# A change to a kernel

A Trainium2 kernel in raw Bass. Each change is traced through the code before it is run; then its result is given, and at the end why.

## The inputs

From the reference program:

~~~python
D_MODEL = 1024
BATCH = 1
SEQ = 512
DEPTH = 1
D_G = D_MODEL // 4
N_GROUPS = 5
D_MIX = N_GROUPS * D_G
N_SUB = 4
HEAD_DIM = D_G // N_SUB
CONV_A = 3
CONV_D = 31
CHUNK = 128
POOL_WINDOWS = (2, 4, 8, 16)
MEM_LEN = 256
LN_EPS = 1e-5
DEEPNORM_ALPHA = (2.0 * DEPTH) ** 0.25
DEEPNORM_BETA = (8.0 * DEPTH) ** -0.25
SPLIT_SIZES = (D_G, D_G, D_G, D_G, D_G, D_G, D_G, D_G, D_G, D_MIX)
D_IN = sum(SPLIT_SIZES)
SPLIT_OFFSETS = tuple(int(o) for o in np.cumsum(SPLIT_SIZES)[:-1])
DEPTH_2 = 2
N_MIXERS = 2
N_MLSTM = (DEPTH_2 + 1) // 2
N_HGRN = DEPTH_2 // 2
CHUNK_2 = 64
M_HEADS = 8
M_DV = D_MODEL // M_HEADS
M_DQK = M_DV // 2
M_QK = M_HEADS * M_DQK
M_V = M_HEADS * M_DV
M_PROJ = 2 * M_QK + 2 * M_V + 2 * M_HEADS
CONV_K = 4
IGATE_CAP = 15.0
HG_EXPAND = 128
HG_HEADS = D_MODEL // HG_EXPAND
HG_DK = HG_EXPAND
HG_DV = D_MODEL // HG_HEADS
HG_PROJ = 2 * HG_HEADS * HG_DK + 2 * D_MODEL
D_FF = 2816
N_EXPERTS = 8
TOP_K = 2
D_FF_EXPERT = D_FF // 2
EPS = 1e-6
NEG = -1e30
def setup_inputs(seed=0):
    out = dict(first_inputs(seed))
    for name, value in second_inputs(seed + 1).items():
        if name != "x":
            out[name + "_2"] = value
    return out
def setup_inputs(seed=0):
    import zlib
    import numpy as np
    out = dict(_drawn_inputs(seed))
    spreads = {}
    factors = {'mem': 3.363,
     'sg_ln_g': 8.0,
     'sg_ln_b': 8.0,
     'sg_b': 4.582,
     'pool_scale': 3.612,
     'cc_dw_b': 8.0,
     'cc_ln_g': 6.406,
     'cc_ln_b': 6.761,
     'w_kv': 3.581,
     'norm1_w_2': 5.624,
     'norm2_w_2': 3.582,
     'final_norm_w_2': 8.894,
     'm_i_bias_2': 8.0,
     'm_conv_b_2': 55.938,
     'm_norm_w_2': 8.0,
     'h_norm_w_2': 8.0}
    for name, (base, spread) in spreads.items():
        noise = np.random.default_rng([zlib.crc32(name.encode()), seed]).standard_normal(out[name].shape)
        drawn = base * np.exp(spread * noise) if base else spread * noise
        out[name] = __import__('jax').numpy.asarray(drawn.astype(out[name].dtype))
    for name, factor in factors.items():
        out[name] = (out[name] * factor).astype(out[name].dtype)
    return out
~~~

## The kernel

This version passes the check below. Parts that the changes do not touch are left out, as marked.

~~~python
from contextlib import ExitStack
import concourse.bass as bass
from concourse import mybir
F32 = mybir.dt.float32
U32 = mybir.dt.uint32
ALU = mybir.AluOpType
ACT = mybir.ActivationFunctionType
AX = mybir.AxisListType.X
P = 128
S = 512
ST = S // P
D = 1024
KD = D // P
# ... lines 14 to 18 left out
FFE = FF // 2
KF = FF // P
KE = FFE // P
# ... lines 22 to 30 left out
CAPS = (CAP, 192, 160, 160, 144, 128, 128, 128)
# ... lines 32 to 35 left out
PARAMS = [("conv_a", TAPS_A * 2), ("sg_g", 2), ("sg_b", 2), ("pool_s", 2), ("dw_w", TAPS_D * 2), ("dw_b", 2),
          ("cc_g", 2), ("cc_b", 2), ("ln_g", 8), ("ln_b", 8), ("c", 8), ("ada_b", 96), ("norm1", 16),
          ("norm2", 16), ("final", 8), ("m_conv_w", TAPS_M * 8), ("m_conv_b", 8), ("m_norm", 8),
          ("lb", 8), ("h_norm", 8), ("mi_b", 1), ("mf_b", 1)]
CONSTS = [("ident", P), ("tri", P), ("neg", P), ("restart", S), ("pinv", 32), ("pwin", 2), ("eps5", 1),
          ("eps6", 1), ("iota", EXPERTS), ("one", 1), ("before", P), ("first_row", EXPERTS), ("tok_id", ST)]
STREAM = [("kv", 4, KD), ("in", 28, KD), ("out", 8, 10), ("m_in", 24, KD), ("m_out", 8, KD),
          ("ffn_up", 2 * KF, KD), ("ffn_down", 16, KE), ("h_in", 32, KD), ("h_out", 8, KD)]
# ... lines 44 to 63 left out
        self.uses, self.last, self.done = [0] * SLOTS, [0] * SLOTS, 0
# ... lines 65 to 78 left out
def rows(i, n):
    return slice(i * n, (i + 1) * n)
class Chip:
    def __init__(self, nc, ctx):
# ... lines 83 to 93 left out
        self.ones1024 = sb("ones1024", [P, P])
# ... lines 95 to 120 left out
        self.ps = ctx.enter_context(nc.psum_tensor("banks", [P, 8, S], F32))
# ... lines 122 to 129 left out
        self.rms_sq, self.rms_sum, self.rms_stat, self.rms_std, self.rms_inv, self.rms_spread, self.rms_half, \
            self.hn_ready = (self.sem(n) for n in (
                "rms_squared", "rms_summed", "rms_stat", "rms_std", "rms_inverse", "rms_spread", "rms_scaled",
# ... lines 133 to 139 left out
    def p(self, name, i=None, n=1):
        a, b = PCOL[name]
        return self.par[:, a:b] if i is None else self.par[:, a + i:a + i + n]
    def c(self, name):
        a, b = CCOL[name]
        return self.cst[:, a:b]
# ... lines 146 to 169 left out
    def one(b, s, use, block=block):
# ... lines 171 to 188 left out
def by_features(m, act, kt, ready=None):
    def block(bank, w):
        for k in range(kt):
            if ready:
                ready(k)
            last = m.nc.tensor.matmul(bank[:, 0:act.shape[2]], w[:, rows(k, P)], act[:, k, :],
# ... lines 195 to 197 left out
def by_tokens(m, act, kt, tiles):
    def block(bank, w):
        for t in range(tiles):
            for k in range(kt):
                last = m.nc.tensor.matmul(bank[:, rows(t, P)], act[:, k, rows(t, P)], w[:, rows(k, P)],
# ... lines 203 to 205 left out
class Norm:
    def __init__(self, m, v, ones, sq, std, eps, centred, waits=True, bank=4):
# ... lines 208 to 211 left out
        self.v, self.ones, self.sq, self.std, self.eps, self.bank = v, ones, sq, std, eps, bank
# ... lines 213 to 219 left out
    def mean(self, m, pe):
        bank, nt = m.ps[:, self.bank, :], self.n
        for i in range(nt):
            last = m.nc.tensor.matmul(bank, self.ones, self.v[:, i, :], start=(i == 0), stop=(i == nt - 1))
        last.then_inc(m.norm_mean, 1)
    def var(self, m, pe):
        nt = self.n
        pe.wait_ge(m.norm_sq, self.k)
        bank = m.ps[:, self.bank + 1, :]
        for i in range(nt):
            last = m.nc.tensor.matmul(bank, self.ones, self.sq[:, i, :], start=(i == 0), stop=(i == nt - 1))
# ... lines 231 to 234 left out
    def square(self, m, act):
# ... lines 236 to 239 left out
        m.nc.scalar.activation(self.sq, self.v, ACT.Square).then_inc(m.norm_sq, 1)
    def root(self, m, act):
        act.wait_ge(m.norm_var, self.k)
        m.nc.scalar.activation(self.std, m.ps[:, self.bank + 1, :], ACT.Sqrt, bias=self.eps).then_inc(m.norm_std, 1)
    def dve(self, m, dve):
        if self.mean_k:
            self.centre(m, dve)
        self.invert(m, dve)
    def centre(self, m, dve):
        dve.wait_ge(m.norm_mean, self.mean_k)
        mean = m.ps[:, self.bank, :].unsqueeze(1).broadcast_to([P, self.n, S])
        m.nc.vector.tensor_tensor(self.v, self.v, mean, ALU.subtract).then_inc(m.norm_cent, 1)
    def invert(self, m, dve):
        dve.wait_ge(m.norm_std, self.k)
        m.vlink.on(dve)(m.nc.vector.reciprocal(self.std, self.std))
    def spread(self, n=None):
        return self.std.unsqueeze(1).broadcast_to([P, n or self.n, S])
class TokenNorm:
    def __init__(self, m, layer, half, spread=True):
        m.rms += 1
        m.rms_spreads += spread
        self.i, self.base, self.sums = m.rms, (m.rms - 1) * KD, (m.rms - 1) * (KD - 1)
        self.spread_n, self.scaled = m.rms_spreads, (m.rms_spreads - 1) * KD
        self.scale, self.shift = scale_of(m, layer, half), shift_of(m, layer, half)
# ... lines 264 to 269 stand in the diff
        m.nc.scalar.activation(self.acc if k == 0 else self.sq[:, k % 2, :], x, ACT.Square,
                               bias=bias).then_inc(m.rms_sq, 1)
    def add(self, m, pool, k):
        pool.wait_ge(m.rms_sq, self.base + k + 1)
        if k:
            pool.wait_ge(m.rms_sum, self.sums + k)
            m.nc.gpsimd.tensor_tensor(self.acc, self.acc, self.sq[:, k % 2, :], ALU.add).then_inc(m.rms_sum, 1)
        else:
            pool.sem_inc(m.rms_sum, 1)
    def stat(self, m, pe, parts):
# ... lines 280 to 286 stand in the diff
        self.stat(m, pe, [(self.acc, m.rms_sum, self.sums + KD - 1),
# ... lines 288 to 294 stand in the diff
    def spread(self, m, pe):
        pe.wait_ge(m.rms_inv, self.i)
        for t in range(ST):
            last = m.nc.tensor.matmul(m.ps[:, 7, rows(t, P)], self.inv[:, t:t + 1].broadcast_to([P, P]), m.c("ident"),
                                      start=True, stop=True)
        last.then_inc(m.rms_spread, 1)
    def scale_tiles(self, m, dve):
        dve.wait_ge(m.rms_spread, self.spread_n)
        for k in range(KD):
            m.nc.vector.scalar_tensor_tensor(m.HN[:, k, :], m.X[:, k, :], self.scale(k), m.ps[:, 7, :], ALU.mult,
                                             ALU.mult).then_inc(m.rms_half, 1)
    def shift_tiles(self, m, act):
        for k in range(KD):
            act.wait_ge(m.rms_half, self.scaled + k + 1)
            m.nc.scalar.activation(m.HN[:, k, :], m.HN[:, k, :], ACT.Identity,
                                   bias=self.shift(k)).then_inc(m.hn_ready, 1)
    def need(self, m, pe):
        return lambda k: pe.wait_ge(m.hn_ready, self.scaled + k + 1)
def give(eng, ins, sem, count):
    ins.then_inc(sem, 1)
    eng.wait_ge(sem, count)
DA, DGT, XC, XA, BA, CA, V, U, Q, GATE = 0, 2, 4, 6, 8, 10, 12, 14, 16, 18
YA, YB, YC, YD, YE = 0, 2, 4, 6, 8
def stage_setup(m, a):
# ... lines 319 to 323 left out
    with nc.Block() as block:
# ... lines 325 to 347 left out
        def _(dve):
            step = m.vlink.on(dve)
            for t, v in ((m.ones128, 1 / P), (m.ones256, 1 / DG), (m.ones1024, 1 / D), (m.ones, 1.0)):
# ... lines 351 to 371 left out
GROUPS, EARLY_GROUPS = 12 * D // COND, 5
# ... lines 373 to 378 left out
def finish_conditioning(m, step, first, last, sums, scales):
    nc = m.nc
    step(nc.vector.tensor_tensor(m.mod[:, 8 * first:8 * last], sums, m.p("ada_b")[:, 8 * first:8 * last], ALU.add))
# ... lines 382 to 385 left out
def spread_group(m, sums, bank, c):
    for j in range(COND // P):
        last = m.nc.tensor.matmul(m.ps[:, bank, c * 8 + j:c * 8 + j + 1], sums[:, rows(j, P)], m.ones[:, 0:1],
                                  start=True, stop=True)
    return last
def stage_first(m):
    nc, A, W, ps = m.nc, m.A, m.W, m.ps
# ... lines 393 to 395 left out
    sums = [wide(m.HN[:, 0:2, :]), wide(m.HN[:, 2:4, :])]
# ... lines 397 to 406 left out
    norm_v = Norm(m, v, m.ones256[:], A[:, 2:4, :], A[:, 29, :], m.c("eps5"), True, waits=False, bank=2)
    norm_c = Norm(m, conv, m.ones256[:], A[:, 2:4, :], A[:, 29, :], m.c("eps5"), True, waits=False, bank=4)
    stat = lambda h, i: m.small[:, 16 * (h % 2) + 4 * i:16 * (h % 2) + 4 * i + 4]
    mx, nmx, rs, ri = ((lambda h, i=i: stat(h, i)) for i in range(4))
# ... lines 411 to 419 left out
    with nc.Block() as block:
# ... lines 421 to 426 left out
        def _(pool):
# ... lines 428 to 444 left out
            for c in range(1, EARLY_GROUPS):
                if c >= 2:
                    pool.wait_ge(acc_done, c - 1)
                for k in range(KD):
                    n = c * KD + k
                    pool.wait_ge(chunk_in[n % CHUNKS], 16 * (n // CHUNKS + 1))
                    src, total, w = chunk[n % CHUNKS], sums[c % 2], m.cond[:, k:k + 1]
# ... lines 452 to 460 left out
        def _(pe):
# ... lines 462 to 464 left out
            product(m, pe, kv, lambda bank, w: next(turn)(bank, w))
# ... lines 466 to 473 left out
            def spread_sums(c):
                pe.wait_ge(acc_ready, c + 1)
                spread_group(m, sums[c % 2], 7, c).then_inc(acc_done, 1)
# ... lines 477 to 576 left out
        def _(act):
# ... lines 578 to 591 left out
            def exps(j):
                for i in range(2):
                    h = 2 * j + i
                    act.wait_ge(score_top, h + 1)
                    for t in range(ST):
                        last = nc.scalar.activation(prob[i][:, t, :], ps[:, 2 + 2 * i + t // 2, rows(t % 2, MEM)],
                                                    ACT.Exp, bias=nmx(h)[:, t:t + 1], scale=0.125,
# ... lines 599 to 638 left out
            for f in range(2):
                last = nc.scalar.activation(conv[:, f, :], conv[:, f, :], ACT.Silu, bias=m.p("cc_b", f),
                                            scale=m.p("cc_g", f))
# ... lines 642 to 647 left out
        def _(dve):
            step = m.vlink.on(dve)
            ready = lambda name: dve.wait_ge(m.evac, out_of(name))
            def taps(first, last):
                for back in range(first, last):
                    for f in range(2):
                        acc = conv[:, f, back:]
                        step(nc.vector.scalar_tensor_tensor(acc, h_in[:, f, :S - back],
                                                            m.p("dw_w", 2 * (TAPS_D - 1 - back) + f), acc,
# ... lines 657 to 673 left out
            for k in range(KD):
                dve.wait_ge(chunk_in[k % CHUNKS], 16 * (k // CHUNKS + 1))
                weigh(m, step, chunk[k % CHUNKS], sums[0], k)
# ... lines 677 to 689 left out
            for f in range(2):
                acc = conv[:, f, last_tap:]
                last = nc.vector.scalar_tensor_tensor(acc, h_in[:, f, :S - last_tap], m.p("dw_w", f), acc, ALU.mult,
# ... lines 693 to 729 left out
            for f in range(2):
                step(nc.vector.tensor_scalar(W[:, YA + f, :], z[:, f, :], m.p("conv_a", 2 * 2 + f), None, ALU.mult))
                for back in (1, 2):
                    acc = W[:, YA + f, back:]
                    step(nc.vector.scalar_tensor_tensor(acc, z[:, f, :S - back], m.p("conv_a", 2 * (2 - back) + f),
                                                        acc, ALU.mult, ALU.add))
# ... lines 736 to 749 left out
def stage_out(m):
    nc, X, ps = m.nc, m.X, m.ps
    plan = m.plans["out"]
    rms = m.norm_after["out"]
    total, sq = m.W[:, 12, :], m.W[:, 13:15, :]
    std, inv = m.small[:, 48:48 + ST], m.small[:, 52:52 + ST]
    summed, mean, centred, squared, stat, rooted, inverse, spread, scaled, shifted = (m.sem("ln_" + n) for n in (
        "summed", "mean", "centred", "squared", "stat", "std", "inverse", "spread", "scaled", "shifted"))
    with nc.Block() as block:
# ... lines 759 to 763 left out
        def _(pool):
# ... lines 765 to 768 left out
            for k in range(KD):
                pool.wait_ge(m.rms_sq, rms.base + k + 1)
                nc.gpsimd.tensor_scalar(X[:, k, :], X[:, k, :], m.p("ln_b", k), None, ALU.add).then_inc(shifted, 1)
        @block.tensor
        def _(pe):
            product(m, pe, plan, by_features(m, m.W[:, 0:10, :], 10))
            pe.wait_ge(summed, KD - 2)
            nc.tensor.matmul(ps[:, 4, :], m.ones1024[:], total, start=True, stop=False)
            pe.wait_ge(m.evac, plan.done + KD)
            nc.tensor.matmul(ps[:, 4, :], m.ones1024[:], X[:, KD - 1, :], start=False, stop=True).then_inc(mean, 1)
            for k in range(KD):
                pe.wait_ge(squared, k + 1)
                for t in range(ST):
                    last = nc.tensor.matmul(ps[:, 5, t:t + 1], sq[:, k % 2, rows(t, P)], m.ones1024[:, 0:1],
                                            start=(k == 0 and t == 0), stop=(k == KD - 1 and t == ST - 1))
                last.then_inc(stat, 1)
# ... lines 785 to 789 left out
            squares = [m.W[:, 10, :]] + [m.W[:, 8 + k % 2, :] for k in range(1, KD)]
            for k in range(KD):
                pe.wait_ge(m.rms_sq, rms.base + k + 1)
                for t in range(ST):
                    last = nc.tensor.matmul(ps[:, 6, t:t + 1], squares[k][:, rows(t, P)], m.ones1024[:, 0:1],
                                            start=(k == 0 and t == 0), stop=(k == KD - 1 and t == ST - 1))
                last.then_inc(m.rms_sum if k < KD - 1 else m.rms_stat, 1)
            rms.spread(m, pe)
        @block.vector
        def _(dve):
# ... lines 800 to 807 left out
            nc.vector.reciprocal(inv, std).then_inc(inverse, 1)
# ... lines 809 to 815 left out
        def _(act):
            nc.scalar.preload_act_table(ACT.Sqrt)
            for k in range(KD):
                act.wait_ge(centred, k + 1)
                if k >= 2:
                    act.wait_ge(stat, k - 1)
                nc.scalar.activation(sq[:, k % 2, :], X[:, k, :], ACT.Square).then_inc(squared, 1)
            act.wait_ge(stat, KD)
            nc.scalar.activation(std, ps[:, 5, 0:ST], ACT.Sqrt, bias=m.c("eps5")).then_inc(rooted, 1)
# ... lines 825 to 844 left out
        last = m.nc.tensor.matmul(m.ps[:, b % BANKS, :], m.ring[:, s, rows(k, P)], act_in[:, k, :], start=(k == 0),
                                  stop=(k == kt - 1))
# ... lines 847 to 853 left out
def stage_m(m):
    nc, A, W, ps = m.nc, m.A, m.W, m.ps
# ... lines 856 to 873 left out
    norms = [Norm(m, values[:, h:h + 1, :], m.ones128[:], W[:, 5:6, :], W[:, 10, :], m.c("eps6"), False, bank=6)
             for h in range(HEADS)]
    EARLY = 6
    with nc.Block() as block:
# ... lines 878 to 884 left out
        def _(pe):
# ... lines 886 to 893 left out
            def totals(h):
# ... lines 895 to 899 left out
                for bank in (6, 7):
                    for i in range(ST):
                        last = nc.tensor.matmul(ps[:, bank, i * P:],
                                                values[:, h, rows(i, P)] if bank == 7 else m.ones[:],
                                                probs[h % 2][:, i, i * P:], start=(i == 0), stop=(i == ST - 1))
                    last.then_inc(counted if bank == 6 else summed, 1)
# ... lines 906 to 970 left out
            norm_out.stat_of_sums(m, pe)
            norm_out.spread(m, pe)
        @block.scalar
        def _(act):
            step = m.alink.on(act)
            def take(kind, h):
                act.wait_ge(m.blocks_done, out_of(kind, h))
                bank = ps[:, at[kind, h] % 2, :]
                to = (A[:, 16 + h, :] if kind == "o" else values[:, h, :] if kind == "v" else
                      raw(convs.index((kind, h))))
                nc.scalar.activation(to, bank, ACT.Sigmoid if kind == "o" else ACT.Copy).then_inc(m.evac, 1)
            def conv_silu(kind, j):
# ... lines 983 to 985 left out
                give(act, nc.scalar.activation(x, x, ACT.Silu, bias=m.p("m_conv_b", j + 4 * (kind == "k"))), conv_out,
# ... lines 987 to 989 left out
            step(nc.scalar.activation(g["i"], g["i"], ACT.Tanh, scale=1 / 15.0))
            step(nc.scalar.activation(g["t"], g["t"], ACT.Exp, scale=-1.0))
            give(act, nc.scalar.activation(g["t"], g["t"], ACT.Ln, bias=m.c("one")[0:HEADS, :]), gate_soft, 1)
# ... lines 993 to 996 left out
            give(act, nc.scalar.activation(g["f"], g["m"], ACT.Exp, scale=-1.0), floor_out, 1)
# ... lines 998 to 1000 left out
            for h in range(HEADS):
                act.wait_ge(edge, h + 1)
                for i in range(ST):
                    c = cT[:, i, h:h + 1]
                    last = nc.scalar.activation(dec[:, i, rows(i, P)], dec[:, i, rows(i, P)], ACT.Exp, bias=c)
                    if i < ST - 1:
                        step(last)
                        step(nc.scalar.activation(dec[:, i, (i + 1) * P:], ps[:, 5, (i + 1) * P:], ACT.Exp, bias=c))
# ... lines 1009 to 1031 left out
        def _(dve):
# ... lines 1033 to 1053 left out
            def finish(h):
                y = values[:, h, :]
                norms[h].dve(m, dve)
                step(nc.vector.scalar_tensor_tensor(y, y, m.p("m_norm", h), norms[h].std, ALU.mult, ALU.mult))
# ... lines 1058 to 1111 left out
def stage_residual(m, name, act_in, kt, gate, nxt, halves=1):
    nc, plan = m.nc, m.plans[name]
    norm = m.norm_after[name]
    with nc.Block() as block:
# ... lines 1116 to 1121 left out
        def _(pe):
            parts = [by_features(m, act_in[:, h * kt:(h + 1) * kt, :], kt) for h in range(halves)]
            turn = iter(parts * plan.n)
            product(m, pe, plan, lambda bank, w: next(turn)(bank, w))
            norm.stat_of_sums(m, pe)
# ... lines 1127 to 1138 left out
        def _(act):
            nc.scalar.preload_act_table(ACT.Sqrt)
# ... lines 1141 to 1148 left out
def stage_ffn(m):
    nc, A, W, ps = m.nc, m.A, m.W, m.ps
# ... lines 1151 to 1154 left out
    late = GROUPS - EARLY_GROUPS
    chunk = [wide(W[:, 2:4, :]), wide(W[:, 4:6, :])] + [wide(A[:, 24 + 2 * i:26 + 2 * i, :]) for i in range(2)]
    sums = [wide(W[:, 6 + 2 * i:8 + 2 * i, :]) for i in range(6)] + [wide(A[:, 22:24, :])]
    pairs = SLOTS // 2
    with nc.Block() as block:
# ... lines 1160 to 1164 left out
        def _(pe):
            product(m, pe, plan, by_features(m, m.HN, KD), first=by_features(m, m.HN, KD, norm.need(m, pe)))
            pe.wait_ge(m.acc_ready, GROUPS)
            for c in range(late):
                last = spread_group(m, sums[c], 4, c)
            last.then_inc(m.acc_done, 1)
        @block.gpsimd
        def _(pool):
            for n in range(late * KD):
# ... lines 1174 to 1191 left out
        def _(dve):
# ... lines 1193 to 1200 left out
            def conditioning(n):
                c, k = divmod(n, KD)
                dve.wait_ge(chunk_in[n % CHUNKS], 16 * ((EARLY_GROUPS * KD + n) // CHUNKS + 1))
                weigh(m, step, chunk[n % CHUNKS], sums[c], k)
# ... lines 1205 to 1207 left out
            per = -(-late * KD // (plan.n // 2 - 2))
            for j in range(plan.n // 2):
                one(j, j % pairs)
                for n in range(per * j, min(per * (j + 1), late * KD)):
                    conditioning(n)
            dve.wait_ge(m.acc_done, EARLY_GROUPS + 1)
            finish_conditioning(m, step, EARLY_GROUPS, GROUPS, ps[:, 4, 0:8 * late],
# ... lines 1215 to 1234 left out
def stage_h(m):
    nc, A, W, ps = m.nc, m.A, m.W, m.ps
# ... lines 1237 to 1241 left out
    lb_in, lb_exp, both, log_in, log_out, b_ready = (m.sem("h_" + n) for n in (
        "lb_in", "lb_exp", "sigmoids", "log_in", "logs", "sums"))
# ... lines 1244 to 1256 left out
    norms = [Norm(m, A[:, h:h + 1, :], m.ones128[:], H[:, 6:7, :], H[:, 7, :], m.c("eps6"), False, bank=6)
# ... lines 1258 to 1261 left out
    with nc.Block() as block:
# ... lines 1263 to 1268 left out
        def _(pe):
# ... lines 1270 to 1353 left out
            norm_out.stat_of_sums(m, pe)
# ... lines 1355 to 1360 left out
        def _(act):
            step = m.alink.on(act)
            def take(kind, h):
                act.wait_ge(m.blocks_done, out_of(kind, h))
                bank = ps[:, at[kind, h] % 2, :]
                if kind == "f":
                    nc.scalar.activation(k_of(h), bank, ACT.Sigmoid, scale=-1.0).then_inc(both, 1)
                    nc.scalar.activation(b_of(h), bank, ACT.Sigmoid).then_inc(m.evac, 1)
                else:
                    to = {"q": q_of, "v": v_of, "g": g_of}[kind](h)
                    nc.scalar.activation(to, bank, ACT.Copy if kind == "v" else ACT.Silu).then_inc(m.evac, 1)
            def logs(h):
                act.wait_ge(log_in, h + 1)
                step(nc.scalar.activation(lo_of(h), lo_of(h), ACT.Ln, scale=1.0 / LN_EDGE))
                give(act, nc.scalar.activation(b_of(h), b_of(h), ACT.Ln), log_out, h + 1)
            def decays(h, j):
# ... lines 1377 to 1380 left out
                step(nc.scalar.activation(e[:, :, 0:half], e[:, :, 0:half], ACT.Exp, scale=-1.0))
                give(act, nc.scalar.activation(e[:, :, half:], e[:, :, half:], ACT.Exp), e_ready, n)
            def edges(h):
                b = b_of(h)
                step(nc.scalar.activation(eq[:, P:], b[:, P:], ACT.Exp))
                for t in range(ST - 1):
                    last = nc.scalar.activation(ek[:, rows(t, P)], b[:, rows(t, P)], ACT.Exp, scale=-1.0,
                                                bias=b[:, (t + 1) * P - 1:(t + 1) * P])
# ... lines 1389 to 1468 left out
        def _(dve):
# ... lines 1470 to 1478 left out
            def sums(h):
# ... lines 1480 to 1493 left out
            def finish(h, i):
                half = rows(i, S // 2)
                y, std = A[:, h, half], norms[h].std[:, half]
                dve.wait_ge(m.norm_std, norms[h].k)
                dve.wait_ge(m.evac, out_of("g", h))
                step(nc.vector.reciprocal(std, std))
                step(nc.vector.scalar_tensor_tensor(y, y, m.p("h_norm", h), std, ALU.mult, ALU.mult))
# ... lines 1501 to 1515 left out
            sums(0)
            forget(1)
            for h in range(HEADS):
                q, k = q_of(h), k_of(h)
                times(h, 1)
                if h == 0:
                    sums(1)
# ... lines 1523 to 1526 left out
                for j in range(1, LEVELS):
# ... lines 1528 to 1540 left out
                    if 0 < h < HEADS - 1 and j == 5:
                        sums(h + 1)
# ... lines 1543 to 1557 left out
def stage_moe(m, a):
    nc, A, W, ps = m.nc, m.A, m.W, m.ps
    norm, final = m.norm_after["h_out"], m.norm_after["moe"]
# ... lines 1561 to 1565 left out
    logits, l2, eq, one1, one2, both, place = (tok(i) for i in range(7))
# ... lines 1567 to 1582 left out
    up, down = 2 * KE, KD
# ... lines 1584 to 1588 left out
    over_at = 3 * ST + GATHERS
    too_many = m.table[0:1, over_at:over_at + 1]
    token_rows = m.table[:, 3 * ST:3 * ST + GATHERS]
    tokens = m.d_tokens.rearrange("(p t q) o -> p q (t o)", t=GATHERS, q=P)
    order = m.sem("e_order")
    BUFS = 8
    x0_banks = (0, 1, 2, 3, 6, 7)
    got = [W[:, 2 * i:2 * i + 2, :].rearrange("p a c -> p (a c)") for i in range(BUFS)]
    got_used = [len(range(i, GATHERS, BUFS)) for i in range(BUFS)]
    flat = A[:].rearrange("p a c -> p (a c)")
    xT = flat[:, 0:KD * ROWS].rearrange("p (k c) -> p k c", c=ROWS)
    hid = flat[:, KD * ROWS:KD * ROWS + KE * CAP].rearrange("p (k c) -> p k c", c=CAP)
    yT = flat[:, KD * ROWS + KE * CAP:KD * ROWS + (KE + KD) * CAP].rearrange("p (k c) -> p k c", c=CAP)
    rows_of = lambda r: out_rows[r % 2][0].rearrange("p a c -> p (a c)")
    silu_t = [W[:, 16 + i, 0:CAP] for i in range(2)]
    out_rows = [(m.HN[:, 4 * i:4 * i + 2, :], m.HN[:, 4 * i + 2:4 * i + 4, :]) for i in range(2)]
    need = [-(-(FIRST[r] + CAPS[r]) // P) for r in range(EXPERTS)]
    last_rank, blank = EXPERTS - 1, sum(CAPS)
    turned_ranks = sum(cap > P for cap in CAPS)
# ... lines 1608 to 1614 stand in the diff
    last_slots, slots_last = flat[:, after:after + S], flat[:, after + S:after + 2 * S]
    other_slots = flat[:, after + 2 * S:after + 2 * S + P]
    of_choice, moved, in_range = m.small[:, 3 * ST:5 * ST], m.small[:, 48:48 + 2 * ST], m.small[:, 28:28 + 2 * ST]
    early_at = over_at + 1 + EXPERTS
    late_at = early_at + 2 * ST
    added_early = lambda d: max(1, 2 * d)
    added_last = lambda d: min(2 * d + 3, 2 * KD)
    idx_in, turned, turned_out, silu, y_turned, y_copied = (
        m.sem("e_" + n) for n in ("rows_in", "turned", "turned_out", "silu", "y_turned", "y_copied"))
    y_stored = [m.sem(f"e_y_stored{i}") for i in range(2)]
    stored = [sum(16 * parts[q] for q in range(i, EXPERTS, 2)) for i in range(2)]
    unstored = [16 * (i == last_rank % 2) for i in range(2)]
    slots_in, slots_turned, slots_out, early_turned, last_mixed, added, mixed = (m.sem("e_" + n) for n in (
        "last_slots", "last_slots_turned", "last_slots_out", "early_turned", "last_mixed", "added", "early_mixed"))
    gathered = [m.sem(f"e_early{t}") for t in range(ST)]
    got_sem = [m.sem(f"e_gathered{i}") for i in range(BUFS)]
    def overflow(eng):
        eng.wait_ge(tables, 1)
        return eng.value_load(too_many, min_val=0, max_val=S)
    def passes(eng, body, between=(), late=None):
        n = body(0)
        with eng.If(n > 0):
            for sem, count in between:
                eng.wait_ge(sem, count)
            if between:
                eng.sem_inc(order, 1)
            with eng.Fori(1, PASSES) as p:
                body(p)
            if late:
                late()
# ... lines 1645 to 1650 left out
    with nc.Block() as block:
        @block.gpsimd
        def _(pool):
# ... lines 1654 to 1662 left out
            def body(p):
                if not first_pass(p):
                    for i in range(2):
                        pool.wait_ge(y_stored[i], stored_by(i, p))
                    pool.sem_inc(order, 1)
                pool.dma_start(token_rows, tokens[p], allow_slow_non_contiguous=True).then_inc(idx_in, 16)
                pool.wait_ge(idx_in, p * 16 + 16)
                pool.sem_inc(order, 1)
                for i in range(first_pass(p), GATHERS):
                    if i > BUFS or not first_pass(p) and i == BUFS:
                        pool.wait_ge(turned, p * GATHERS + (i - BUFS))
                        pool.sem_inc(order, 1)
                    nc.gpsimd.indirect_dma_start(
                        got[i % BUFS], None, m.d_rows,
                        bass.IndirectOffsetOnAxis(ap=token_rows[:, i:i + 1], axis=0)
                    ).then_inc(got_sem[i % BUFS], 16)
                if not first_pass(p):
                    return
                pool.wait_ge(turned, GATHERS - 1)
                pool.wait_ge(tables, 2)
                n = overflow(pool)
                for i in range(2):
# ... lines 1685 to 1691 stand in the diff
                for t in range(ST):
                    for j in range(2):
                        c = at + j * ST + t
                        nc.gpsimd.indirect_dma_start(
                            got[2 * t + j], None, table, bass.IndirectOffsetOnAxis(ap=m.table[:, c:c + 1], axis=0)
                        ).then_inc(gathered[t], 16)
            def late():
                pool.wait_ge(turned, PASSES * GATHERS - 1)
                for i in range(2):
                    pool.wait_ge(y_stored[i], PASSES * stored[i] - unstored[i])
                pool.sem_inc(order, 1)
                gather(m.d_result, late_at)
            passes(pool, body, [(added, 2 * KD)], late)
        @block.sync
        def _(sp):
            sp.wait_ge(ids, 1)
            def body(p):
                with sp.Fori(0, EXPERTS) as r:
                    e = sp.value_load(m.table[0:1, bass.ds(r + (over_at + 1), 1)], min_val=0, max_val=EXPERTS - 1)
# ... lines 1711 to 1717 left out
                return overflow(sp) if first_pass(p) else None
            passes(sp, body)
            for k in range(KD):
                sp.wait_ge(m.rms_half, final.scaled + k + 1)
# ... lines 1722 to 1724 left out
        def _(pe):
# ... lines 1726 to 1735 left out
            nc.tensor.matmul(ps[:, 5, 0:(ST + 1) * EXPERTS], m.c("before"), both_of(ST + 1), start=True, stop=False)
# ... lines 1737 to 1751 left out
            def body(p):
# ... lines 1753 to 1763 left out
                    for k in range(KD):
                        last = nc.tensor.transpose(ps[:, 4 + k // 4, rows(k % 4, P)], yT[:, k, 0:P], m.c("ident"))
                    tail = CAPS[r] - P
                    for k in range(KD if tail else 0):
                        last = nc.tensor.transpose(ps[0:tail, 6 + k // 4, rows(k % 4, P)], yT[:, k, P:CAPS[r]],
                                                   m.c("ident"))
                    last.then_inc(y_turned, 1)
                if not first_pass(p):
                    pe.wait_ge(y_copied, p * copies)
                    pe.sem_inc(order, 1)
                    for i in range(need[0]):
                        turn(i)
                for r in range(EXPERTS):
                    base, cap = r * total + done, CAPS[r]
                    if first_pass(p) and r == 0:
                        pe.wait_ge(x0_out, KD)
                    else:
                        pe.wait_ge(turned_out, p * GATHERS + (need[r] - 1))
# ... lines 1782 to 1788 stand in the diff
                        if b == 4 and 0 < r <= turned_ranks:
                            turn_result(r - 1)
                        if closing and b >= up:
                            turn_early(b - up)
                        if b == up:
                            if 0 < r <= turned_ranks:
                                pe.wait_ge(y_copied, p * copies + 2 * r)
                                pe.sem_inc(order, 1)
                            for i in tiles_beside(p, r):
                                turn(i)
                            pe.wait_ge(m.evac, p * per_pass + (base + up))
                            pe.sem_inc(order, 1)
                        pe.wait_ge(m.loaded[s], p * (16 * used[s] * EXPERTS) + 16 * (uses[s] + r * used[s] + b // SLOTS + 1))
                        prev = b - BANKS if b >= BANKS else max(range(b, total, BANKS)) - total
                        pe.wait_ge(m.evac, p * per_pass + (base + prev + 1))
                        kt = KD if b < up else KE
                        for k in range(kt):
                            if closing and b > up and k == kt // 2:
                                mix_last(b - up - 1)
                            w, act = m.ring[:, s, rows(k, P)], (xT[:, k, FIRST[r]:FIRST[r] + cap] if b < up else
                                                                hid[:, k, 0:cap])
                            if b >= up and r >= turned_ranks:
                                w, act = act, w
                            last = nc.tensor.matmul(ps[:, b % BANKS, 0:cap], w, act, start=(k == 0),
                                                    stop=(k == kt - 1))
# ... lines 1814 to 1820 stand in the diff
                    last = nc.tensor.transpose(ps[:, 6, rows(t, P)], last_slots[:, rows(t, P)], m.c("ident"))
                last.then_inc(slots_turned, 1)
            def turn_early(d):
                if d >= 2:
                    pe.wait_ge(added, added_early(d - 2))
                for t in range(ST):
                    pe.wait_ge(mixed, t + 1)
                    last = nc.tensor.transpose(ps[:, 4 + d % 2, rows(t, P)], got[2 * t][:, rows(d, P)], m.c("ident"))
                last.then_inc(early_turned, 1)
            def mix_last(d):
                pe.wait_ge(slots_out, 1)
                if d >= 2:
                    pe.wait_ge(added, added_last(d - 2))
                pe.wait_ge(m.evac, last_rank * total + done + up + d + 1)
                nc.tensor.matmul(ps[:, 6 + d % 2, :], rows_of(last_rank)[:, rows(d, P)], slots_last, start=True,
                                 stop=True).then_inc(last_mixed, 1)
            def late():
                pe.wait_ge(m.evac, PASSES * per_pass + done)
                pe.wait_ge(y_copied, PASSES * copies)
                pe.wait_ge(turned_out, PASSES * GATHERS - 1)
                pe.wait_ge(mixed, 2 * ST)
                for k in range(KD):
                    for t in range(ST):
                        last = nc.tensor.transpose(ps[:, k, rows(t, P)], got[2 * t][:, rows(k, P)], m.c("ident"))
                last.then_inc(early_turned, 1)
# ... lines 1846 to 1852 stand in the diff
            for t in range(ST):
                act.wait_ge(row_ready, t + 1)
                give(act, nc.scalar.activation(x_rows[:, t, :].rearrange("p (a c) -> p a c", c=S),
                                               ps[:, 2 * (t % 2):2 * (t % 2) + 2, :], ACT.Copy,
                                               scale=norm.inv[:, t:t + 1]), row_out, t + 1)
                act.dma_start(m.d_rows[rows(t, P), :], x_rows[:, t, :]).then_inc(row_stored, 16)
            for k in range(KD):
                act.wait_ge(x0_made, k + 1)
                nc.scalar.activation(xT[:, k, 0:CAP], ps[:, x0_banks[k % len(x0_banks)], 0:CAP], ACT.Identity,
                                     bias=norm.shift(k), scale=norm.scale(k)).then_inc(x0_out, 1)
            act.wait_ge(exp_in, 1)
            give(act, nc.scalar.activation(w2, w2, ACT.Exp), exp_out, 1)
            def body(p):
                def take_turned(i):
                    act.wait_ge(turned, p * GATHERS + i)
                    pair = 4 + 2 * (i % 2)
                    for k in range(KD):
                        last = nc.scalar.activation(xT[:, k, rows(i, P)], ps[:, pair + k // 4, rows(k % 4, P)],
                                                    ACT.Identity, bias=norm.shift(k), scale=norm.scale(k))
# ... lines 1872 to 1889 left out
                    act.dma_start(result_rows(FIRST[r], P),
                                  main.rearrange("p a c -> p (a c)")).then_inc(y_stored[r % 2], 16)
                if not first_pass(p):
                    for i in range(need[0]):
                        take_turned(i)
                for r in range(EXPERTS):
                    base, cap = r * total + done, CAPS[r]
                    closing = first_pass(p) and r == last_rank
                    if closing:
                        n = overflow(act)
                    for j in range(KE):
                        if j == 2 and 0 < r <= turned_ranks:
                            take_result(r - 1)
                        if j == 2 and closing:
                            act.wait_ge(slots_turned, 1)
                            nc.scalar.activation(slots_last, ps[:, 6, :], ACT.Copy).then_inc(slots_out, 1)
                        act.wait_ge(m.blocks_done, p * per_pass + (base + 2 * j + 1))
                        act.wait_ge(m.evac, p * per_pass + (base + max(2 * (j - 1), 0)))
                        nc.scalar.activation(silu_t[j % 2][:, 0:cap], ps[:, 2 * j % BANKS, 0:cap],
# ... lines 1909 to 1914 stand in the diff
                        if r < turned_ranks:
                            to = yT[:, d, 0:cap]
                        else:
                            to = rows_of(r)[:, rows(d, P)]
                            if d == 0:
                                rows_free(r)
                        nc.scalar.activation(to, ps[:, b % BANKS, 0:cap], ACT.Copy).then_inc(m.evac, 1)
                        if closing and d >= 2:
                            square(d - 2)
                    if closing:
                        square(KD - 2)
                        square(KD - 1)
                        for i in range(2):
                            act.wait_ge(y_stored[i], stored[i] - unstored[i])
                        return n
                    if r >= turned_ranks:
                        act.wait_ge(m.evac, p * per_pass + (base + total))
                        store(r, out_rows[r % 2][0])
                for i in range(2):
                    act.wait_ge(y_stored[i], p * stored[i] + (stored[i] - unstored[i]))
                act.sem_inc(order, 1)
            def square(k):
                act.wait_ge(added, added_last(k))
                final.square(m, act, k, m.X[:, k, :])
            def late():
# ... lines 1940 to 1946 stand in the diff
            step = m.vlink.on(dve)
            def best(l, top, one):
                step(nc.vector.tensor_reduce(top, l, AX, ALU.max))
                step(nc.vector.tensor_tensor(eq, l, wide(top), ALU.is_equal))
                step(nc.vector.tensor_tensor(eq, eq, over("iota"), ALU.mult))
                step(nc.vector.tensor_reduce(at, eq, AX, ALU.min))
                step(nc.vector.tensor_tensor(one, over("iota"), wide(at), ALU.is_equal))
            step(nc.vector.memset(W[:, 5, ST * EXPERTS:(ST + 1) * EXPERTS], 0.0))
            step(nc.vector.tensor_tensor(logits, ps[:, 7, 0:ST * EXPERTS].rearrange("p (t e) -> p t e", e=EXPERTS),
                                         wide(norm.inv), ALU.mult))
            step(nc.vector.tensor_tensor(logits, logits, tokens_wide(ps[:, 4, 0:EXPERTS]), ALU.add))
            best(logits, top1, one1)
            step(nc.vector.scalar_tensor_tensor(l2, one1, -BIG, logits, ALU.mult, ALU.add))
            best(l2, top2, one2)
            give(dve, nc.vector.tensor_tensor(both, one1, one2, ALU.add), chosen, 1)
            give(dve, nc.vector.tensor_tensor(w2, top2, top1, ALU.subtract), exp_in, 1)
            dve.wait_ge(placed, 1)
            ranks = ps[:, 5, 0:(ST + 1) * EXPERTS].rearrange("p (t e) -> p t e", e=EXPERTS)
# ... lines 1965 to 2028 left out
            def mix(t, turn):
                dve.wait_ge(gathered[t], 32 * turn)
                a1, a2 = got[2 * t], got[2 * t + 1]
                step(nc.vector.tensor_scalar(a1, a1, w1[:, t:t + 1], None, ALU.mult))
                give(dve, nc.vector.scalar_tensor_tensor(a1, a2, w2[:, t:t + 1], a1, ALU.mult, ALU.add), mixed,
                     ST * (turn - 1) + t + 1)
            def add(k, bank, count):
                give(dve, nc.vector.scalar_tensor_tensor(m.X[:, k, :], ps[:, bank, :], gate2(k), m.X[:, k, :],
                                                         ALU.mult, ALU.add), added, count)
            def add_early(d):
                dve.wait_ge(early_turned, d + 1)
                add(d, 4 + d % 2, added_early(d))
            def add_last(d):
                dve.wait_ge(last_mixed, d + 1)
                add(d, 6 + d % 2, added_last(d))
            def late():
                for t in range(ST):
                    mix(t, 2)
                dve.wait_ge(early_turned, KD + 1)
                for k in range(KD):
                    add(k, k, 2 * KD + k + 1)
# ... lines 2050 to 2058 stand in the diff
                    closing = first_pass(p) and r == last_rank
                    if closing:
                        n = overflow(dve)
                    for j in range(KE):
                        dve.wait_ge(silu, p * (KE * EXPERTS) + (r * KE + j + 1))
# ... lines 2064 to 2071 stand in the diff
                            add_early(d)
                            add_last(d - 1)
                        add_last(KD - 1)
                        return n
            passes(dve, body, late=late)
            final.invert(m, dve)
            final.scale_tiles(m, dve)
def program(nc, a):
    with ExitStack() as ctx:
        m = Chip(nc, ctx)
        m.stream, m.cond_w = Stream(), a["cond_w"]
        stream = m.stream
        m.plans = {name: stream.place(n, kt, a["w_" + name], ORDERS.get(name)) for name, n, kt in STREAM
                   if "w_" + name in a}
        m.norm_after = {name: TokenNorm(m, *which) for name, which in (
            ("out", (0, 0)), ("m_out", (0, 1)), ("ffn_down", (1, 0)), ("h_out", (1, 1, False)),
            ("moe", (1, 1)))}
        stage_setup(m, a)
        stage_first(m)
# ... lines 2091 to 2093 left out
        stage_residual(m, "ffn_down", m.A, KE, gate_of(m, 0, 1), "h_in", halves=2)
# ... lines 2095 to 2101 left out
def lay_out(np, i):
# ... lines 2103 to 2106 left out
    vectors = {"conv_a": i["conv_a_w"], "sg_g": i["sg_ln_g"], "sg_b": i["sg_ln_b"], "pool_s": i["pool_scale"],
               "dw_w": i["cc_dw_w"], "dw_b": i["cc_dw_b"], "cc_g": i["cc_ln_g"], "cc_b": i["cc_ln_b"],
               "ln_g": i["ln_g"], "ln_b": i["ln_b"], "c": i["c_2"], "ada_b": i["ada_b_2"],
               "norm1": i["norm1_w_2"], "norm2": i["norm2_w_2"], "final": i["final_norm_w_2"],
# ... lines 2111 to 2116 left out
    consts = {"ident": s == t, "tri": s <= t, "neg": np.where(s > t, -BIG, 0.0),
              "restart": np.broadcast_to(np.arange(S) % P != 0, (P, S)),
              "pinv": (1.0 / np.minimum(np.arange(16)[None, None, :] + 1, win[:, :, None])).reshape(P, 32),
              "pwin": 1.0 / win, "eps5": np.full((P, 1), 1e-5), "eps6": np.full((P, 1), 1e-6),
# ... lines 2121 to 2146 left out
    down = i["ffn_w_down_2"][0].reshape(2, KE, P, KD, P).transpose(3, 0, 2, 1, 4)
# ... lines 2148 to 2164 left out
~~~

## The check

Each version is built for the chip and then run in the instruction-level simulator with its race detector on. The run must end, and the outputs must be finite and agree with the reference within bounds. A version can fail by a data race, a semaphore race, a deadlock, NaN or inf, wrong values, a read of memory that it has not written, or a refusal by the build. The simulator fills memory that was never written with NaN and refuses most reads of bytes that still belong to an earlier tile.

## Change 1, to the kernel above

~~~diff
--- before.py
+++ after.py
@@ -264,6 +264,7 @@
         self.sq = m.W[:, 8:10, :]
         self.acc = m.W[:, 10, :]
         self.std, self.inv = m.small[:, 40:40 + ST], m.small[:, 44:44 + ST]
+        self.bank = 6
     def square(self, m, act, k, x, bias=0.0):
         if k >= 2:
             act.wait_ge(m.rms_sum, self.sums + k - 1)
@@ -280,7 +281,7 @@
         for n, (part, sem, count) in enumerate(parts):
             pe.wait_ge(sem, count)
             for t in range(ST):
-                last = m.nc.tensor.matmul(m.ps[:, 6, t:t + 1], part[:, rows(t, P)], m.ones1024[:, 0:1],
+                last = m.nc.tensor.matmul(m.ps[:, self.bank, t:t + 1], part[:, rows(t, P)], m.ones1024[:, 0:1],
                                           start=(n == 0 and t == 0), stop=(n == len(parts) - 1 and t == ST - 1))
         last.then_inc(m.rms_stat, 1)
     def stat_of_sums(self, m, pe):
@@ -288,7 +289,7 @@
                           (self.sq[:, (KD - 1) % 2, :], m.rms_sq, self.base + KD)])
     def root(self, m, act):
         act.wait_ge(m.rms_stat, self.i)
-        m.nc.scalar.activation(self.std, m.ps[:, 6, 0:ST], ACT.Sqrt, bias=m.c("eps6")).then_inc(m.rms_std, 1)
+        m.nc.scalar.activation(self.std, m.ps[:, self.bank, 0:ST], ACT.Sqrt, bias=m.c("eps6")).then_inc(m.rms_std, 1)
     def invert(self, m, dve):
         dve.wait_ge(m.rms_std, self.i)
         m.nc.vector.reciprocal(self.inv, self.std).then_inc(m.rms_inv, 1)
@@ -1608,7 +1609,7 @@
     copies = 2 * turned_ranks
     parts = [2 if cap > P else 1 for cap in CAPS]
     after = KD * ROWS + KE * CAP
-    final.scale = lambda k: m.p("final", k)
+    final.scale, final.bank = lambda k: m.p("final", k), 4
     final.sq = flat[:, after:after + 2 * S].rearrange("p (a c) -> p a c", c=S)
     final.acc = flat[:, after + 2 * S:after + 3 * S]
     after += KD * CAP
@@ -1685,7 +1686,7 @@
                     pool.wait_ge(y_stored[i], stored[i] - unstored[i])
                 pool.sem_inc(order, 1)
                 gather(m.d_first, early_at)
-                for k in range(KD - 1):
+                for k in range(KD - 2):
                     final.add(m, pool, k)
                 return n
             def gather(table, at):
@@ -1782,7 +1783,6 @@
                     pe.sem_inc(order, 1)
                     closing = first_pass(p) and r == last_rank
                     if closing:
-                        n = overflow(pe)
                         turn_slots()
                     for b in range(total):
                         s = b % SLOTS
@@ -1814,7 +1814,7 @@
                         last.then_inc(m.blocks_done, 1)
                     if closing:
                         mix_last(KD - 1)
-                        return n
+                        return overflow(pe)
             def turn_slots():
                 pe.wait_ge(slots_in, 1)
                 for t in range(ST):
@@ -1846,7 +1846,9 @@
                 pe.wait_ge(added, 3 * KD + 1)
                 pe.sem_inc(order, 1)
             passes(pe, body, [(added, 2 * KD)], late)
-            final.stat_of_sums(m, pe)
+            final.stat(m, pe, [(final.acc, m.rms_sum, final.sums + KD - 2),
+                               (final.sq[:, 0, :], m.rms_sq, final.base + KD - 1),
+                               (final.sq[:, 1, :], m.rms_sq, final.base + KD)])
             final.spread(m, pe)
         @block.scalar
         def _(act):
@@ -1909,6 +1911,8 @@
                                              ACT.Silu).then_inc(silu, 1)
                     for i in tiles_beside(p, r):
                         take_turned(i)
+                    if closing:
+                        nc.scalar.preload_act_table(ACT.Sqrt)
                     for d in range(down):
                         b = up + d
                         act.wait_ge(m.blocks_done, p * per_pass + (base + b + 1))
@@ -1940,7 +1944,7 @@
                 act.wait_ge(added, 3 * KD)
                 nc.scalar.activation(flat[:, 0:KD * S], m.X[:].rearrange("p a c -> p (a c)"),
                                      ACT.Square).then_inc(m.rms_sq, 1)
-            passes(act, body, [(added, 2 * KD), (m.rms_sum, final.sums + KD - 1)], late)
+            passes(act, body, [(added, 2 * KD), (m.rms_sum, final.sums + KD - 2)], late)
             final.root(m, act)
         @block.vector
         def _(dve):
@@ -2050,9 +2054,9 @@
                 squares = flat[:, 0:KD * S].rearrange("p (a c) -> p a c", c=S)
                 dve.wait_ge(m.rms_sq, final.base + KD + 1)
                 step(nc.vector.tensor_tensor(final.acc, squares[:, 0, :], squares[:, 1, :], ALU.add))
-                for k in range(2, KD - 1):
+                for k in range(2, KD - 2):
                     step(nc.vector.tensor_tensor(final.acc, final.acc, squares[:, k, :], ALU.add))
-                give(dve, nc.vector.tensor_copy(final.sq[:, (KD - 1) % 2, :], squares[:, KD - 1, :]), added, 3 * KD + 1)
+                give(dve, nc.vector.tensor_copy(final.sq, squares[:, KD - 2:KD, :]), added, 3 * KD + 1)
             def body(p):
                 for r in range(EXPERTS):
                     base, cap = r * total + done, CAPS[r]
@@ -2064,8 +2068,8 @@
                         dve.wait_ge(m.blocks_done, p * per_pass + (base + 2 * j + 2))
                         nc.vector.tensor_tensor(hid[:, j, 0:cap], silu_t[j % 2][:, 0:cap],
                                                 ps[:, (2 * j + 1) % BANKS, 0:cap], ALU.mult).then_inc(m.evac, 2)
-                        if closing and j >= KE - ST:
-                            mix(j - (KE - ST), 1)
+                        if closing and 4 <= j < 4 + ST:
+                            mix(j - 4, 1)
                     if closing:
                         add_early(0)
                         for d in range(1, KD):
~~~

### Trace

1. Hunks in order.
   - `TokenNorm` gains `self.bank = 6`; `stat` and `root` use it in place of the literal PSUM bank 6.
   - `final.scale, final.bank = lambda ..., 4`: the last norm's statistic moves to bank 4.
   - Pool runs `final.add` for `range(KD - 2)`, touching `rms_sum`, `final.acc` and `final.sq`.
   - PE's `overflow(pe)` moves from the start of the closing rank to its end.
   - PE's final statistic becomes three parts: `acc`, `sq[:, 0]`, `sq[:, 1]`.
   - ACT preloads the Sqrt table in the closing rank.
   - ACT's `between` wait drops to `final.sums + KD - 2`.
   - DVE `late` sums squares 0..5 and copies squares 6 and 7 into `final.sq`.
   - DVE `mix` moves from j = 7..10 to j = 4..7 (KE = 1408/128 = 11).

2. Python form. Does `lambda k: m.p("final", k), 4` swallow the 4? A lambda body ends at the comma, so the right side is a pair and `final.bank` is 4. The other norms keep 6, the old literal.

3. Square and add counts, with KD = 8 and S0 = `final.sums`. Pool's k=0 does `pool.sem_inc(m.rms_sum, 1)`, giving S0+1; k=3 gives S0+4; k=5, now the last, gives S0+6. ACT `square(k)` waits for `self.sums + k - 1`. Square 6 writes `sq[:, 0]` after S0+5, when add 4 has read that half. Square 7 writes `sq[:, 1]` after S0+6, when add 5 has read it. Every wait is reachable with only six adds, and no half is overwritten early. Two readers of the old maximum S0+7 matter: ACT's `between` and PE's `stat_of_sums`. Both are changed, to S0+6. `final` is the last norm made in `norm_after`, so no later base is upset.

4. Statistic contents. `acc` after S0+6 holds squares 0..5. `sq[:, 0]` is read after `rms_sq` base+7, which is square 6, and `sq[:, 1]` after base+8, square 7. Eight squares, each once. The start flag is set only at n=0, t=0. By the Trainium skill's PSUM page this clears the written bits of the whole bank, so columns 1..3 overwrite on the first part and all four add on parts two and three. No other group is open in bank 4 then: the block products use `b % BANKS`, and on the path without overflow passes the last other bank 4 writer on PE is `turn_early(6)`, earlier in program order.

5. Is bank 4 still being read when the statistic starts? In the closing rank the readers are `add_early(d)` with bank `4 + d % 2`. The counts run: `add_early(0)` gives 1; `add_early(1)` 2 and `add_last(0)` 3; `add_early(6)` 12 and `add_last(5)` 13; `add_early(7)` 14, `add_last(6)` 15, `add_last(7)` 16. The first part waits for S0+6, which follows add 5, which follows square 5, which waits for `added_last(5)` = 13. So on the path without overflow passes `add_early(6)`, the last bank 4 reader, finished at 12. After 13 the DVE reads bank 5 (`add_early(7)`), 6 and 7. No same-bank meeting with bank 4 remains. Bank 6, the old choice, would have met `add_last(6)`; the move to 4 is consistent with the earlier start.

6. Bank 7 and the root. `final.root` reads bank 4 after `rms_stat`, incremented by the last matmul. `spread` writes bank 7 after `rms_inv`, which descends from square 7 and so from `added` 16, after `add_last(7)` has read bank 7. Ordered.

7. Moving `overflow(pe)`. It waits `tables` at 1 and reads `too_many`, at `over_at`. Could a later pass overwrite that word first? Pool's later writes are `token_rows`, columns 3*ST up to 3*ST+GATHERS, ending just before `over_at`; the bytes are disjoint. The lost early wait guards only that read, since `turn_slots` has its own `slots_in` wait. Non-closing ranks return nothing, as they did.

8. Earlier `mix`: does DVE stopping at j = 4 for `gathered[0]` at 32 form a cycle? The gather needs `turned` at GATHERS-1, `tables` 2, and `y_stored` for ranks other than 7. The caps above 128 are the first five, taking CAP as above 128, so `turned_ranks` is 5. Ranks 0..4 are stored at j==2 of the following rank, and ranks 5 and 6 through `store` at the end of their own loop. ACT has issued all seven before entering rank 7. PE's rank 7 waits `turned_out` at need[7]-1 before its blocks, so the tile turns are also behind it, with GATHERS taken as need[7] (its definition is left out). None of the requirements needs the DVE's evacuation of rank 7 block j = 4. The place where `tables` is raised to 2 is left out, and the printed rank body contains no such increment. No cycle follows.

9. Bytes of the earlier `mix`. It writes `got[2t]`, inside W tiles 0..15; concurrent `silu_t` uses W 16 and 17, and `hid` lies in A. The mix waits for both gathers of t, 32 = 2*16. `turn_early` still waits for `mixed` t+1, and those counts keep their order. Running earlier exposes no different reader.

10. ACT preload. After it the closing rank runs Copy and Square, and later Sqrt. Does the new table lack those? `stage_out` preloads Sqrt and runs Square, and the skill's ScalarE page names copy as filler in every set. The Silu of repeated passes sits in the conditional; that page says the back end puts a load before each activation that needs one. This is a matter of timing in the main path.

11. Overflow path. ACT waits S0+6 and `added` 16 before later passes reuse the yT region holding `acc` and `sq`; pool's final read of either half ended at S0+6, and squares 6 and 7 are ACT's own writes, ordered before ACT's own yT writes by ACT's later `turned_out`, PE's wait for it, and ACT's wait for PE's `blocks_done`. In `late`, ACT's one wide Square brings `rms_sq` to base+9, the DVE waits for it, sums `range(2, 6)` onto 0+1, and copies `squares[:, 6:8, :]` to `final.sq`: both [128, 2, 512]. The source ends at column 4096; the destination starts at KD*ROWS+KE*CAP, beyond it as KD*ROWS is 1024 per row tile and several tiles exist. PE's `late` waits `added` 25 before the statistic, so bank 4 transposes, read by `add(4, 4, 21)`, are finished too.

12. Forecast. No fault was found. The riskiest new access is the early statistic write to PSUM bank 4 beside the DVE's remaining adds; `act.wait_ge(added, added_last(k))` at 13 for k=5, carried through `rms_sq` and `rms_sum`, places it after the last bank 4 read. A pass is expected; the remaining doubt lies in left-out lines and the table preload.

Verdict before the run: it passes the check (chance of passing: 88 in 100).

### Result

The version passed the check. It also gave the right result on a Trainium2 chip.

## Why change 1 passed

A near version failed with a data race:

~~~text
PsumBankConflict: PSUM bank conflict (core 0): PE WRITE(banks) and the earlier DVE READ(banks) both use PSUM bank 6, partitions 0-31, and nothing orders them: the earlier instruction is DVE instruction #956 and engine PE is only synchronized with DVE instructions through #954.
[cut]
~~~

From that version to this one:

~~~diff
--- before.py
+++ after.py
@@ -265,4 +265,5 @@
         self.acc = m.W[:, 10, :]
         self.std, self.inv = m.small[:, 40:40 + ST], m.small[:, 44:44 + ST]
+        self.bank = 6
     def square(self, m, act, k, x, bias=0.0):
         if k >= 2:
@@ -281,5 +282,5 @@
             pe.wait_ge(sem, count)
             for t in range(ST):
-                last = m.nc.tensor.matmul(m.ps[:, 6, t:t + 1], part[:, rows(t, P)], m.ones1024[:, 0:1],
+                last = m.nc.tensor.matmul(m.ps[:, self.bank, t:t + 1], part[:, rows(t, P)], m.ones1024[:, 0:1],
                                           start=(n == 0 and t == 0), stop=(n == len(parts) - 1 and t == ST - 1))
         last.then_inc(m.rms_stat, 1)
@@ -289,5 +290,5 @@
     def root(self, m, act):
         act.wait_ge(m.rms_stat, self.i)
-        m.nc.scalar.activation(self.std, m.ps[:, 6, 0:ST], ACT.Sqrt, bias=m.c("eps6")).then_inc(m.rms_std, 1)
+        m.nc.scalar.activation(self.std, m.ps[:, self.bank, 0:ST], ACT.Sqrt, bias=m.c("eps6")).then_inc(m.rms_std, 1)
     def invert(self, m, dve):
         dve.wait_ge(m.rms_std, self.i)
@@ -1609,5 +1610,5 @@
     parts = [2 if cap > P else 1 for cap in CAPS]
     after = KD * ROWS + KE * CAP
-    final.scale = lambda k: m.p("final", k)
+    final.scale, final.bank = lambda k: m.p("final", k), 4
     final.sq = flat[:, after:after + 2 * S].rearrange("p (a c) -> p a c", c=S)
     final.acc = flat[:, after + 2 * S:after + 3 * S]
~~~

The riskiest spot is the final statistic's first PE write to PSUM. The first part now waits for `final.sums + KD - 2`, that is add 5, hence square 5, hence `added_last(5)` = 13. The DVE may still have three adds to run: `add_early(7)` in bank 5 (count 14), `add_last(6)` in bank 6 (15) and `add_last(7)` in bank 7 (16). On the path without overflow passes, the last bank 4 reader, `add_early(6)`, ended at 12. So `final.bank` = 4, carried into `stat` and `root` as `self.bank`, keeps the write clear of them.

The near version wrote the literal bank 6. Its message names a PE write and an earlier DVE read of bank 6 by #956, with PE synchronized only through #954. Likely #954 is `add_last(5)` and #956 `add_last(6)`; the message gives no source lines.

In the kernel before the change, bank 6 was safe because `stat_of_sums` first waited for `self.sums + KD - 1`, hence square 6 and `added` 15, which is `add_last(6)`.

The rule, that two engines on one bank and quadrant need an order, is in the message and agrees with the Trainium skill's PSUM page. The near version on a chip: not run.

The trace in hindsight. The forecast was right. Step 5 decided it: it counted `added` to 13 before the first statistic write, placed `add_early(6)` at 12, and saw that bank 6 "would have met `add_last(6)`", which is the pair the near message most likely names. Step 4's claim that no other group is open in bank 4 rests on BANKS, and step 8 on CAP, GATHERS and the place where `tables` reaches 2; those lines are left out. The result settles the doubt over the table preload and the earlier `mix` on the path that ran; whether the overflow passes of step 11 were taken is not shown.

To carry over. When a matmul is allowed to start on a lower semaphore count, list the reads of its PSUM bank by the other engines that come after that count; a bank protected by the old count may no longer be.
